# A change to a kernel

A Trainium2 kernel in raw Bass. Each change is traced through the code before it is run; then its result is given, and at the end why.

## The inputs

From the reference program:

~~~python
D_MODEL = 1024
BATCH = 1
SEQ = 512
DEPTH = 1
CHUNK = 64
Q_BLOCK = 128
DA_HEADS = 4
DA_HEAD_DIM = 64
DA_WIDTH = DA_HEADS * 2 * DA_HEAD_DIM
SB_HEADS = 8
SB_HEAD_DIM = 64
SB_WIDTH = SB_HEADS * SB_HEAD_DIM
MIX_WIDTH = DA_WIDTH + SB_WIDTH
IN_WIDTH = 3 * DA_WIDTH + 3 * SB_WIDTH
REL_BUCKETS = 32
REL_MAX_DIST = 128
N_GROUPS = 4
EXPERTS_PER_GROUP = 8
N_EXPERTS = N_GROUPS * EXPERTS_PER_GROUP
TOP_K = 2
EXPERT_HIDDEN = 512
MOE_BLOCK = 256
EPS = 1e-6
CTX_LEN = 256
GRID_W = 64
FOURIER_GROUPS = 4
FOURIER_GROUP_DIM = 128
FOURIER_WIDTH = FOURIER_GROUPS * FOURIER_GROUP_DIM
MLA_HEADS = 8
QK_NOPE_DIM = 64
QK_ROPE_DIM = 32
V_HEAD_DIM = 64
Q_LORA_RANK = 256
KV_LORA_RANK = 128
MIX_WIDTH_2 = FOURIER_WIDTH + MLA_HEADS * V_HEAD_DIM
KV_COL = FOURIER_WIDTH + Q_LORA_RANK
IN_WIDTH_2 = FOURIER_WIDTH + Q_LORA_RANK + KV_LORA_RANK + QK_ROPE_DIM
D_FF = -(-8 * D_MODEL // (3 * 256)) * 256
ROPE_BASE = 10000.0
NORM_EPS = 1e-6
_drawn_inputs = setup_inputs
def setup_inputs(seed=0):
    out = dict(first_inputs(seed))
    for name, value in second_inputs(seed + 1).items():
        if name != "x":
            out[name + "_2"] = value
    return out
def setup_inputs(seed=0):
    import zlib
    import numpy as np
    out = dict(_drawn_inputs(seed))
    spreads = {}
    factors = {'qn_g': 2.677,
     'kn_g': 3.153,
     'lam_q1': 62.068,
     'sb_out_g': 2.824,
     'b_router_g': 53.608,
     'b_router_e': 6.544,
     'ctx_2': 3.155,
     'g_q_a_2': 8.0,
     'g_kv_a_2': 2.978,
     'lam_k2': 2.77,
     'subln_g': 4.071,
     'g_ffn': 2.86,
     'b_ada_2': 3.83,
     'g_post_mix_2': 4.877,
     'g_pre_ffn_2': 3.261,
     'g_post_ffn_2': 4.54}
    for name, (base, spread) in spreads.items():
        noise = np.random.default_rng([zlib.crc32(name.encode()), seed]).standard_normal(out[name].shape)
        drawn = base * np.exp(spread * noise) if base else spread * noise
        out[name] = __import__('jax').numpy.asarray(drawn.astype(out[name].dtype))
    for name, factor in factors.items():
        out[name] = (out[name] * factor).astype(out[name].dtype)
    return out
~~~

## The kernel

This version passes the check below. Parts that the changes do not touch are left out, as marked.

~~~python
from contextlib import ExitStack
import numpy as np
import concourse.bass as bass
from concourse import mybir
F32 = mybir.dt.float32
F32R = mybir.dt.float32r
SBUF_BYTES = 229376
I32 = mybir.dt.int32
ALU = mybir.AluOpType
ACT = mybir.ActivationFunctionType
AX = mybir.AxisListType.X
EPS = 1e-6
NSLOT = 5
SLOT = 4096
CAP = 64
NE = 32
NOVF = 15
NTILE = NE + NOVF
NCOL = NTILE + 1
NOBODY = 99999.0
NEG = -1e30
LN_EXP = 6
PROJ = (3, 4, 5, 2, 0, 1)
N_PARAM = 927
C_ID, C_BLK, C_ONE, C_NTRI, C_NONE, C_STRI, C_REV, C_IOTA, C_IE, C_THR, C_PERM, C_I99, C_THH, C_FOLD, C_TOK, C_END = (
    0, 128, 256, 384, 512, 640, 768, 896, 1024, 1056, 1064, 1192, 1200, 1208, 1272, 1276)
class Steps:
    def __init__(self, e, sem):
        self.e, self.sem, self.n = e, sem, 0
    def __call__(self, ins):
        self.n += 1
        ins.then_inc(self.sem, 1)
        self.e.wait_ge(self.sem, self.n)
def bc(a, n):
    return a.unsqueeze(len(a.shape)).to_broadcast(list(a.shape) + [n])
def mid(a, n):
    return a.unsqueeze(1).to_broadcast([a.shape[0], n, a.shape[1]])
def each(a):
    return a.unsqueeze(1).unsqueeze(1).to_broadcast([128, 2, 4, 32])
def mm(e, o, l, r, first, last):
    return e.matmul(o, l, r, start=first, stop=last, skip_group_check=True)
def acc(e, o, pairs):
    for k, (l, r) in enumerate(pairs):
        m = mm(e, o, l, r, k == 0, k == len(pairs) - 1)
    return m
def three(e, o, lh, ll, rh, rl, first, last):
    mm(e, o, lh, rh, first, False)
    mm(e, o, lh, rl, False, False)
    return mm(e, o, ll, rh, False, last)
def program(nc, I, out):
    ctx = ExitStack()
    with ctx:
        body(nc, ctx, I, out)
def body(nc, ctx, I, out):
    base, end = {}, [-(-(SBUF_BYTES - nc.sbuf_bytes_remaining) // 32) * 32]
    def sb(name, shape, dt=F32):
        base[name] = end[0]
        end[0] += -(-4 * int(np.prod(shape[1:])) // 32) * 32
        assert end[0] <= SBUF_BYTES
        return nc.alloc_sbuf_tensor_at(name, shape, dt, offset=base[name])
    def again(name, shape, on, at=0):
        return nc.alloc_sbuf_tensor_at(name, shape, F32R, offset=base[on] + 4 * at)
    def sem(name):
        return ctx.enter_context(nc.semaphore(name))
    ring = sb("ring", [128, NSLOT, SLOT])
    X = sb("X", [128, 4, 1024])
    B1 = sb("B1", [128, 4096])
    B23 = sb("B23", [128, 12288])
    B2, B3 = B23[:, 0:4096], B23[:, 4096:12288]
    TO = sb("TO", [128, 4096])
    TMP = sb("TMP", [128, 4096])
    CST = sb("CST", [128, C_END])
    PRM = sb("PRM", [128, N_PARAM + 320])
# ... lines 74 to 79 stand in the diff
    tdram = nc.dram_tensor("table", (CAP * NCOL, 2), F32, kind="Internal").ap()
    xndram = nc.dram_tensor("xnormed", (512, 1024), F32, kind="Internal").ap()
    bdram = nc.dram_tensor("biasrow", (4, 640), F32, kind="Internal").ap()
    ident = CST[:, C_ID:C_ID + 128]
    blk = CST[:, C_BLK:C_BLK + 128]
    ones = CST[:, C_ONE:C_ONE + 128]
    ntri = CST[:, C_NTRI:C_NTRI + 128]
    none = CST[:, C_NONE:C_NONE + 128]
    stri = CST[:, C_STRI:C_STRI + 128]
    rev = CST[:, C_REV:C_REV + 128]
    iota = CST[:, C_IOTA:C_IOTA + 128]
    iexp = CST[:, C_IE:C_IE + 32]
    thr, thh = CST[:, C_THR:C_THR + 7], CST[:, C_THH:C_THH + 7]
    i99 = CST[:, C_I99:C_I99 + 8]
    perm = CST[:, C_PERM:C_PERM + 128]
    tok = CST[:, C_TOK:C_TOK + 4]
    fold, fold_t = (CST[:, C_FOLD + 32 * k:C_FOLD + 32 * k + 32] for k in range(2))
    at = [0]
    def prm(n):
        at[0] += n
        assert at[0] <= N_PARAM + 320
        return PRM[:, at[0] - n:at[0]]
    g_attn, g_ffn, g_pre, g_pref, g_post, g_postf = (prm(8) for _ in range(6))
    qg, kg, sbg, slg, kvg = (prm(1) for _ in range(5))
    qag = prm(2)
    bada = prm(48)
    cc = prm(16).rearrange("p (k r) -> p k r", r=2)
    lam = prm(256)
    brt = prm(36)
    WR = prm(512).rearrange("p (c n) -> p c n", c=8)
    RB = prm(4)[0:32, :]
    assert at[0] == N_PARAM
    MOD = prm(96).rearrange("p (k r) -> p k r", r=2)
    Am = prm(16).rearrange("p (k r) -> p k r", r=2)
    Af = prm(8)
    GPm, GPf = prm(8), prm(8)
    ss, rs = prm(4), prm(4)
    sso, rso = prm(16), prm(16)
    nlam = prm(1)
    lt = prm(4)
    mx, nm, zz, rz = (prm(6) for _ in range(4))
    S = prm(8).rearrange("p (j t) -> p j t", j=2)
    small = prm(64)
    epsc = prm(1)
    incl = prm(32)
    xn = B1[:, :].rearrange("p (t n) -> p t n", t=4)
    junk, JX = TMP[:, 0:1024], TMP[:, 1024:2048]
    OHB = TMP[0:32, 3072:3712]
    brs = B3[0:4, 6144:6784]
    HH, HL = (again(n, [128, 8, 512], o) for n, o in (("HH", "B23"), ("HL", "TO")))
    dq, dk, sq, sk = (B3[:, 2048 * m:2048 * m + 2048].rearrange("p (m n) -> p m n", m=4) for m in range(4))
    dv = B1[:, 0:2048].rearrange("p (t n) -> p t n", t=4)
    sv = B1[:, 2048:4096].rearrange("p (t n) -> p t n", t=4)
    INIT = B1[0:64, 0:2 * NCOL].rearrange("p (n w) -> p n w", w=2)
    ADA_AT = {1: 0, 4: 1, 6: 2, 9: 3, 11: 4, 13: 5}
    SK_BANKS, DV_BANKS = (4, 5, 6, 3), (4, 5, 6, 3)
    UH, UL = ([again(f"{n}{k}", [128, 1024], "ring", SLOT * 3 + 2048 * k + a) for k in range(2)] for n, a in (("UH", 0), ("UL", 1024)))
    NORM = [ring[:, 0, 1280:1792], LW[:, 0:512]]
    TB = TO[:, 0:2048].rearrange("p (h n) -> p h n", h=4)
    SSQ = B2[:, 3584:4096]
    OD = TO[:, 2048:4096].rearrange("p (t n) -> p t n", t=4)
    CS = MISC[:, 0:256].rearrange("p (k r) -> p k r", r=32)
    lj, jk = MISC[:, 256:320], MISC[:, 320:448]
    ce = small[:, 0:16].rearrange("p (k r) -> p k r", r=2)
    AD = [TMP[:, 2048 + 512 * g:2560 + 512 * g] for g in range(2)] + [B2[:, 2048 + 512 * g:2560 + 512 * g] for g in range(2)]
    Z0 = small[:, 32:48]
    E = [[TMP[:, 1024 * k + 512 * j:1024 * k + 512 * j + 512] for j in range(2)] for k in range(3)]
    WT = [TMP[:, 3072 + 512 * k:3584 + 512 * k] for k in range(2)]
    DA = [(qt, h) for qt in (3, 2, 1, 0) for h in range(4)]
    oT = B3[:, 4096:6144].rearrange("p (m n) -> p m n", m=4)
    LP = [TMP[:, 1280 * k:1280 * k + 1280] for k in range(2)]
    AE = [TMP[:, 2560:3840], ring[:, 4, 2560:3840], ring[:, 0, 0:1280]]
    LH = [again(f"LH{k}", [128, 1280], "ring", SLOT * 4 + 1280 * k) for k in range(2)]
    LL = [again(f"LL{k}", [128, 1280], "TMP", 1280 * k) for k in range(2)]
    TRI = again("TRI", [128, 256], "TMP", 3840)
    ntr, nor = TRI[:, 0:128], TRI[:, 128:256]
    off = [0, 512, 896, 1152]
    grp = [(0, 512), (512, 896), (896, 1280)]
    split = [(0, 512), (512, 896), (896, 1152)]
    blocks = [[0], [1], [2, 3]]
    odv = TO[:, 2048:4096].rearrange("p (g n) -> p g n", n=128)
# ... lines 161 to 164 left out
    h2T = B3[:, 0:4096].rearrange("p (c n) -> p c n", c=8)
# ... lines 166 to 181 left out
    hcT = TO[:, 0:2048].rearrange("p (c n) -> p c n", c=8)
    crows = TO[:, 2048:4096].rearrange("p (t n) -> p t n", t=2)
# ... lines 184 to 201 left out
    WX = [B3[:, 0:4096], B2, ring[:, 3, :]]
# ... lines 203 to 215 left out
    DR = [B2[:, 128 * k:128 * k + 128] for k in range(4)]
    FT = B3[:, 0:1281]
    FCOS, FSIN = [FT[:, 257 * k:257 * k + 257] for k in range(2)], [FT[:, 514 + 255 * k:769 + 255 * k] for k in range(2)]
    FMID = FT[0:1, 1024:1281]
    CW, SW = B3[:, 2048:2560], B3[:, 2560:3072]
    Vv = B3[:, 4352:7424].rearrange("p (t n) -> p t n", t=6)
    KV = B3[:, 7424:7936]
    catT = B2.rearrange("p (c n) -> p c n", c=8)
    RC, RSn = TMP[:, 3072:3584], TMP[:, 3584:4096]
    qa = TO[:, 0:1024].rearrange("p (m n) -> p m n", m=2)
    QSQ, qden = [TMP[:, 0:512], TMP[:, 512:1024]], TMP[:, 0:512]
    QB = [ring[0:96, 3, 512 * h:512 * h + 512] for h in range(8)]
    KB = [ring[0:96, 4, 768 * h:768 * h + 768] for h in range(5)] + [TO[0:96, 1024 + 768 * h:1792 + 768 * h] for h in range(3)]
    KR = KB[0][64:96, :]
    KVc = ring[:, 4, 3840:4096]
    kraw_c, kraw = TO[:, 3328:3584], TO[:, 3584:4096]
    RT = LW[:, 0:512]
    KSQ, KDEN = TMP[:, 1024:1536], TMP[:, 1536:2048]
    xr, ur = TMP[:, 0:512], TMP[:, 512:1024]
    gpm = TO[:, 0:1024]
    gpf = TMP[:, 3072:4096]
    DG = [B2[:, 2048 + 512 * n:2560 + 512 * n] for n in range(4)]
    UT = [TMP[:, 0:512], TMP[:, 2048:2560]]
    UO = [TMP[:, 2560:2816], TMP[:, 2816:3072]]
    AG, FS = [TMP[:, 512:1024], TMP[:, 1024:1536]], TMP[:, 1536:2048]
    AM = [B3[0:1, 1408:1536], B3[0:1, 1536:1664]]
    PT = [B[:, 0:3072].rearrange("p (k n) -> p k n", k=6) for B in (B1, B3)]
    E2 = [TMP[:, 768 * k:768 * k + 768] for k in range(3)]
    sc = 96.0 ** -0.5
    yt = TMP[:, 1024:2048]
    XH, XL = (again(n, [128, 8, 512], "ring", SLOT * k) for n, k in (("XH", 3), ("XL", 4)))
    WH = [again(f"WH{k}", [128, 2048], o, 0) for k, o in enumerate(("B1", "TO"))]
    WL = [again(f"WL{k}", [128, 2048], o, 2048) for k, o in enumerate(("B1", "TO"))]
    xn3 = B3[:, 4096:8192].rearrange("p (t n) -> p t n", t=4)
    HF = [TMP[:, 2048 + 256 * k:2304 + 256 * k] for k in range(4)]
    aT = B23[:, 0:11264].rearrange("p (f n) -> p f n", f=22)
    SG = [TMP[:, 2048 + 512 * k:2560 + 512 * k] for k in range(2)]
    items, I_PROJ, I_ADA = [], [], {}
    for n in range(24):
        if n % 4 == 0:
            I_PROJ.append(len(items))
            items.append(I["w_in"][PROJ[n // 4]])
        if n in ADA_AT:
            I_ADA[ADA_AT[n]] = len(items)
            items.append(I["w_ada_2"][ADA_AT[n]])
    for b in range(6, 12):
        I_ADA[b] = len(items)
        items.append(I["w_ada_2"][b])
    ada_of = {i: b for b, i in I_ADA.items()}
    I_WO = len(items)
    items += [I["w_o"][h] for h in range(2)]
    I_EXP = len(items)
    use = []
    for x in range(NE):
        use += [(x, 0), (x, 1)]
        if 2 <= x < NE - 2 and x % 2 == 0:
            use += [(x - 2, 2), (x - 2, 3)]
    use += [(NE - 4, 2), (NE - 4, 3), (None, None), (NE - 2, 2), (NE - 2, 3)]
    item_of = {u: I_EXP + n for n, u in enumerate(use)}
    for x, part in use:
        if x is None:
            items.append(I["w_in_2"][:, 0:3328])
        elif part < 2:
            items.append(I["w13"][2 * x + part])
        else:
            items.append(I["w2"].rearrange("e p (h n) -> h e p n", h=2)[part - 2, x:x + 2].rearrange("r p n -> p r n"))
    i1 = item_of[None, None]
    iw, i0 = len(items), len(items) + 1
    items += [I["w_b_2"], I["w_in_2"][:, 3328:7424]]
    I_OUT = len(items)
    items += [I["w_out_2"][h] for h in range(2)]
    I_GU = len(items)
    items += [I["w_gu_2"][b] for b in range(11)]
    I_DN = len(items)
    items += [I["w_down_2"][:, 4096 * b:min(4096 * b + 4096, 22528)] for b in range(6)]
    turns = []
    for x in range(NE):
        turns += [(x, 0), (x, 1)]
        if 2 <= x < NE - 2 and x % 2 == 0:
# ... lines 295 to 303 stand in the diff
        if i < I_EXP:
# ... lines 305 to 317 stand in the diff
            freed[k] = order[i]
        before.append(max([j for j in range(i) if where[j] == k], default=None))
        where.append(k)
        count[k] += 16
        landed.append(count[k])
# ... lines 323 to 329 stand in the diff
    W1, W0 = slot(i1, 8, 416), slot(i0, 8, 512)
    WQ = slot(iw, 2, 768)
    WKV = slot_at(iw, 1536, 2560)
# ... lines 333 to 339 stand in the diff
        sem(n) for n in ("prm_in", "cst_in", "ohb_in", "brow_out", "tbr_in", "zero_out"))
    x_sq, xs_act = sem("x_sq"), sem("xs_act")
    eps_set, zero_set, x_rstd, xn_act, xn_dve, qg_set, brow_mm, brow_cp = (
        sem(n) for n in ("eps_set", "zero_set", "x_rstd", "xn_act", "xn_dve", "qg_set", "brow_mm", "brow_cp"))
    xT_mm, hT_hi, hT_lo, proj_hi, proj_lo, proj_mm = (
        sem(n) for n in ("xT_mm", "hT_hi", "hT_lo", "proj_hi", "proj_lo", "proj_mm"))
    dn_act, dn_mm, dqk_out, dv_out, sq_out, sk_out, sv_out = (
        sem(n) for n in ("dn_act", "dn_mm", "dqk_out", "dv_out", "sq_out", "sk_out", "sv_out"))
    tb_set, lam_dot, lam_exp, lam_set, cs_exp, cs_set = (
        sem(n) for n in ("tb_set", "lam_dot", "lam_exp", "lam_set", "cs_exp", "cs_set"))
    da_r, da_q = sem("da_r"), sem("da_q")
    da_s, da_max, da_exp, da_w, da_T, da_wt, da_o, od_out = (
        sem(n) for n in ("da_s", "da_max", "da_exp", "da_w", "da_T", "da_wt", "da_o", "od_out"))
    ada_mm, ada_row, ada_T, ada_mod, mod_set = (sem(n) for n in ("ada_mm", "ada_row", "ada_T", "ada_mod", "mod_set"))
    tri_set, sb_z, sb_log, sb_relu, sb_lsel, sb_split, sb_s, sb_exp, sb_asel, sb_o, sb_oT = (
        sem(n) for n in ("tri_set", "sb_z", "sb_log", "sb_relu", "sb_lsel", "sb_split", "sb_s", "sb_exp", "sb_asel", "sb_o", "sb_oT"))
    sbn_act, sbn_mm, sbn_out, od_sq, od_rs, od_nrm, od_T, od_hi, od_lo, so_hi, so_lo = (
        sem(n) for n in ("sbn_act", "sbn_mm", "sbn_out", "od_sq", "od_rs", "od_nrm", "od_T", "od_hi", "od_lo", "so_hi", "so_lo"))
    wo_hi, wo_lo, wo_mm, x1 = (sem(n) for n in ("wo_hi", "wo_lo", "wo_mm", "x1"))
    h2_sq, h2_rs, h2_T, h2c_act, h2c_dve, h2n, lg_mm, lg_cp, lg_T, rt_step, ms_set, rank_mm, s0_set = (
        sem(n) for n in ("h2_sq", "h2_rs", "h2_T", "h2c_act", "h2c_dve", "h2n", "lg_mm", "lg_cp", "lg_T", "rt_step", "ms_set", "rank_mm", "s0_set"))
    eg_sub, e2_sub, eg_exp, gate_set, si_set = (sem(n) for n in ("eg_sub", "e2_sub", "eg_exp", "gate_set", "si_set"))
    oh_set, ga_mm, ga_xt, up_mm, up_sl, up_hg, hg_T, ht_cp, dn_mm2, yh_set, yl_set = (
        sem(n) for n in ("oh_set", "ga_mm", "ga_xt", "up_mm", "up_sl", "up_hg", "hg_T", "ht_cp", "down_mm", "yh_set", "yl_set"))
    tbl_out, tbl_in, idx_set, xn_out, xg_zero, row_set, cm_mm, cm_add = (
        sem(n) for n in ("tbl_out", "tbl_in", "idx_set", "xn_out", "xg_zero", "row_set", "cm_mm", "cm_add"))
    xg_in, pair_set = sem("xg_in"), sem("pair_set")
    up_half, dn_half, tail_mm, xo_sq = (sem(n) for n in ("up_half", "dn_half", "tail_mm", "xo_sq"))
    cleared = sem("cleared")
    ctx_in, cr_act, cr_dve, cT_mm, cT_dve = (sem(n) for n in ("ctx_in", "cr_act", "cr_dve", "cT_mm", "cT_dve"))
    cx_mm, cx_act, cx_dve = (sem(n) for n in ("cx_mm", "cx_act", "cx_dve"))
    go_dve, go_pe, go_act, ov_dve, ov_pe, ov_act, ov_wa, ov_wb, ov_w2, ov_step, ov_done = (
        sem(n) for n in ("go_dve", "go_pe", "go_act", "ov_dve", "ov_pe", "ov_act", "ov_wa", "ov_wb", "ov_w2", "ov_step", "ov_done"))
    spent = x_in + [prm_in, cst_in, ohb_in, brow_out, tbr_in, zero_out, eps_set, x_rstd, x_sq, xs_act, xn_act, xn_dve, qg_set, brow_mm, brow_cp,
                    xT_mm, hT_hi, hT_lo, proj_hi, proj_lo, proj_mm, dn_act, dn_mm, dqk_out, dv_out, sq_out, sk_out, sv_out,
                    tb_set, lam_dot, lam_exp, lam_set, cs_exp, cs_set, da_s, da_max, da_exp, da_w, da_q, da_r, da_T, da_wt, da_o, od_out,
                    ada_mm, ada_row, ada_T, ada_mod, tri_set, sb_z, sb_log, sb_relu, sb_lsel, sb_split, sb_s, sb_exp,
                    sb_asel, sb_oT, sbn_act, sbn_mm, sbn_out, od_sq, od_rs, od_nrm, od_T, od_hi, od_lo, so_hi, so_lo, wo_hi, x1,
                    sb_o, wo_lo, wo_mm, h2_sq, h2_rs, h2_T, h2c_act, h2c_dve, lg_mm, lg_cp, lg_T]
    again_ = iter(spent)
    ft_in, rope_in, out_done = (next(again_) for n in ("ft_in", "rope_in", "out_done"))
    xo_act, xo_T, hT_dve, hT_act = (next(again_) for n in ("xo_act", "xo_T", "hT_dve", "hT_act"))
    qa_mm, qa_act, qa_dve, qn_mm, kv_mm, kr_act, kvn_act, kvn_mm, kvn_dve = (
        next(again_) for n in ("qa_mm", "qa_act", "qa_dve", "qn_mm", "kv_mm", "kr_act", "kvn_act", "kvn_mm", "kvn_dve"))
    qr_mm, q_dve, q_act, kr_mm, kr_dve, pos_mm, pos_act, pos_dve, tu_mm, tu_dve = (
        next(again_) for n in ("qr_mm", "q_dve", "q_act", "kr_mm", "kr_dve", "pos_mm", "pos_act", "pos_dve", "tu_mm", "tu_dve"))
    v_mm, v_act, k_mm, k_dve, k_act, kr_pool = (next(again_) for n in ("v_mm", "v_act", "k_mm", "k_dve", "k_act", "kr_pool"))
    dg_set, sp_mm, sp_cp, cw_mm, cw_cp, fi_mm, fi_cp, eo_set, fc_mm, fc_cp, ft_mm, ft_cp, fo_cp = (
        next(again_) for n in ("dg_set", "sp_mm", "sp_cp", "cw_mm", "cw_cp", "fi_mm", "fi_cp", "eo_set", "fc_mm", "fc_cp", "ft_mm", "ft_cp", "fo_cp"))
    ml_s, ml_max, ml_e, ml_n, ml_T, ml_pt, ml_o, ml_cat = (
        next(again_) for n in ("ml_s", "ml_max", "ml_e", "ml_n", "ml_T", "ml_pt", "ml_o", "ml_cat"))
    wout_mm, gm_act, gm_dve, x3_act, x3n = (next(again_) for n in ("wout_mm", "gm_act", "gm_dve", "x3_act", "x3n"))
    h3_T, h3_act, h3_dve, h3_hi, h3_lo = (next(again_) for n in ("h3_T", "h3_act", "h3_dve", "h3_hi", "h3_lo"))
    gu_last, last_mm, gf_u = (sem(n) for n in ("gu_last", "last_mm", "gf_u"))
    ws_hi, ws_lo, gu_mm, sg_act, at_dve, as_hi, as_lo, down_mm, gf_act, gf_dve = (
        next(again_) for n in ("ws_hi", "ws_lo", "gu_mm", "sg_act", "at_dve", "as_hi", "as_lo", "ffn_down_mm", "gf_act", "gf_dve"))
    def consumed(j):
        if j in ada_of:
            return ada_mm, ada_of[j] + 1
        if j < I_WO:
            return proj_lo, 4 * I_PROJ.index(j) + 4
        if j < I_EXP:
            return wo_lo, 4 * (j - I_WO) + 4
        if j < I_OUT and j in (i1, iw, i0):
            return (kv_mm, 2) if j == i1 else (k_mm, 4) if j == iw else (fi_mm, 4)
        if j < I_OUT:
            x, part = use[j - I_EXP]
            return (up_half, up_mm, dn_half, dn_mm2)[part], x // 2 + 1 if part >= 2 else x + 1
        if j < I_GU:
            return wout_mm, 8
        if j < I_DN:
            return ws_lo, 2 * (j - I_GU) + 2
        return ws_lo, 22 + 2 * (j - I_DN) + 2
    def passes(step):
        def go(e):
            n = e.alloc_register("passes")
            e.reg_load(n, SMI[0:1, 8:9])
            with e.If_ne(n, 0):
                with e.Fori(0, e.snap(n, min_val=1, max_val=NOVF)):
                    step(e)
        return go
    def sp_pass(e):
        for s in (go_dve, go_pe, go_act):
            e.sem_inc(s, 1)
        e.wait_ge(ov_dve, 1)
        x = e.value_load(icell[:, 0:1], min_val=0, max_val=NE - 1)
        for h, w_in in enumerate((ov_wa, ov_wb)):
            e.dma_start(WX[h], I["w13"].rearrange("(e h) p n -> h e p n", h=2)[h, bass.ds(x, 1)].rearrange("e p n -> p (e n)")).then_inc(w_in, 16)
        e.dma_start(WX[2], I["w2"][bass.ds(x, 1)].rearrange("e p n -> p (e n)")).then_inc(ov_w2, 16)
        e.wait_ge(ov_dve, 6)
        for s in (ov_dve, ov_pe, ov_act, ov_wa, ov_wb, ov_w2):
            e.sem_clear(s)
    def sync(e):
        def load(i):
            n = items[i].shape[1:]
            to = slot_at(i, 0, n[0]) if len(n) == 1 else slot_at(i, 0, 4096).rearrange("p (r n) -> p r n", r=2)
            e.dma_start(to, items[i]).then_inc(slot_in[where[i]], 16)
        for t in range(4):
            e.dma_start(X[:, t, :], I["x"][0, 128 * t:128 * t + 128, :]).then_inc(x_in[t], 16)
        e.dma_start(slot_at(0, 0, 1024), items[0][:, 0:1024]).then_inc(unit0_in, 16)
        e.dma_start(PRM[:, 0:N_PARAM], I["PRM"]).then_inc(prm_in, 16)
        e.dma_start(slot_at(0, 1024, 4096), items[0][:, 1024:4096]).then_inc(slot_in[where[0]], 16)
        for i in range(1, 4):
            load(i)
        e.wait_ge(brow_cp, 2)
        e.dma_start(bdram, brs).then_inc(brow_out, 16)
        e.wait_ge(brow_out, 16)
        for i in range(4, I_ADA[8]):
            e.wait_ge(*consumed(before[i]))
            load(i)
        e.wait_ge(proj_mm, 24)
        for h in range(4):
            e.dma_start(TB[:, h, :], bass.AP(tensor=bdram.tensor, offset=640 * h, ap=[[1, 128], [1, 512]])).then_inc(tbr_in, 16)
        e.wait_ge(sb_o, 4)
# ... lines 454 to 474 stand in the diff
                    e.sem_clear(s)
                e.nop().then_inc(cleared, 1)
            if i == I_EXP + 72:
                e.wait_ge(*consumed(last_in_TO))
                e.dma_start(crows, I["ctx_2"][0].rearrange("(t p) n -> p t n", p=128)).then_inc(ctx_in, 16)
            e.wait_ge(*consumed(before[i]))
            load(i)
        e.wait_ge(dn_mm2, NE // 2 - 1)
        e.wait_ge(si_set, 1)
# ... lines 484 to 489 stand in the diff
            e.wait_ge(*consumed(before[i]))
            load(i)
        for k in range(4):
            for c, n in ((slice(0, 1024), 2),) if k < 3 else ((slice(0, 512), 1), (slice(512, 1024), 2)):
                e.wait_ge(gf_dve, 2 * k + n)
                e.dma_start(out[0, 128 * k:128 * k + 128, c], X[:, k, c]).then_inc(out_done, 16)
        e.wait_ge(out_done, 16 * 5)
    def gpsimd(e):
        e.wait_ge(xT_mm, 8)
        e.memset(INIT[:, :, 0], NOBODY).then_inc(zero_set, 1)
        e.memset(INIT[:, :, 1], 0.0).then_inc(zero_set, 1)
        def select(d):
            return e.affine_select(out=d, in_=d, compare_op=ALU.is_gt, fill=0.0, base=0, pattern=[[1, 128]], channel_multiplier=-1)
        for i in range(9):
            for g in (2, 1, 0):
                if i < 8:
                    e.wait_ge(sb_relu, 3 * i + 3 - g)
                    for c in blocks[g]:
                        select(LP[i % 2][:, off[c]:off[c] + 128]).then_inc(sb_lsel, 1)
                if i >= 1:
                    e.wait_ge(sb_exp, 3 * (i - 1) + 3 - g)
                    for c in blocks[g]:
                        select(AE[(i - 1) % 3][:, off[c]:off[c] + 128]).then_inc(sb_asel, 1)
        e.wait_ge(si_set, 1)
        e.wait_ge(gate_set, 2)
        for k in range(4):
            for j in range(2):
                e.indirect_dma_start(out=tdram, out_offset=bass.IndirectOffsetOnAxis(ap=SI[:, j, k:k + 1], axis=0),
                                     in_=SRC[:, k, j, :], in_offset=None).then_inc(tbl_out, 16)
        e.wait_ge(idx_set, 1)
        e.wait_ge(xn_out, 16)
        for p in range(2, NE // 2):
            e.wait_ge(ga_mm, 2 * p)
            e.memset(XG, 0.0).then_inc(xg_zero, 1)
            e.wait_ge(xg_zero, p - 1)
            e.indirect_dma_start(out=XG, out_offset=None, in_=xndram, in_offset=bass.IndirectOffsetOnAxis(ap=IDX[:, p:p + 1], axis=0),
                                 bounds_check=511, oob_is_err=False).then_inc(xg_in, 16)
        e.wait_ge(cleared, 1)
        e.wait_ge(kr_dve, 3)
        e.wait_ge(cx_dve, 3)
        e.wait_ge(qa_dve, 2)
        for h in range(1, 8):
            e.tensor_copy(KB[h][64:96, :], KR).then_inc(kr_pool, 1)
    def pe_pass(e):
        e.wait_ge(go_pe, 1)
        e.sem_clear(go_pe)
        e.wait_ge(ht_cp, NE)
        e.wait_ge(cm_add, 4 * NE - 8)
        e.wait_ge(ov_dve, 1)
        for c in range(8):
            m = acc(e, P[0][:, 64 * c:64 * c + 64], [(xn[:, i, 128 * c:128 * c + 128], OX[0][:, i, :]) for i in range(4)])
        m.then_inc(ov_pe, 1)
        for k in range(4):
            for d in range(2):
                m = mm(e, P[5][64 * d:64 * d + 64, 128 * k:128 * k + 128], OGX[:, k, :], ident, True, True)
        m.then_inc(ov_pe, 1)
        e.wait_ge(ov_dve, 2)
        e.wait_ge(ov_wa, 16)
        e.wait_ge(ov_wb, 16)
        for c in range(8):
            for j, r in enumerate((64, 0)):
                m = mm(e, P[2][r:r + 64, :], XX[:, c, :], WXU[c // 4][:, j, c % 4, :], c == 0, c == 7)
        m.then_inc(ov_pe, 1)
        e.wait_ge(ov_dve, 3)
        for f in range(4):
            m = e.transpose(P[4][:, 64 * f:64 * f + 64], HX[:, 128 * f:128 * f + 128], ident[0:64, 0:64])
        m.then_inc(ov_pe, 1)
        e.wait_ge(ov_dve, 4)
        e.wait_ge(ov_w2, 16)
        for f in range(4):
            for h in range(2):
                m = mm(e, P[6][64 * h:64 * h + 64, :], TX[:, f, :], WX2[:, h, f, :], f == 0, f == 3)
        m.then_inc(ov_pe, 1)
        e.wait_ge(ov_dve, 5)
        e.wait_ge(ov_act, 2)
        for k in range(4):
            for h in range(2):
                m = mm(e, P[2 * k + h], OGT[64 * h:64 * h + 64, 128 * k:128 * k + 128], YX[64 * h:64 * h + 64, :], True, True)
        m.then_inc(ov_pe, 1)
    def tensor(e):
# ... lines 570 to 579 left out
        def ada_product(b):
            w, o = slot(I_ADA[b], 8, 512), P[7 if b < 6 else 5]
# ... lines 582 to 586 left out
            e.wait_ge(slot_in[where[I_ADA[b]]], landed[I_ADA[b]])
# ... lines 588 to 596 left out
        for n in range(16):
            kind, u = n // 4, n % 4
            hi, lo = UH[n % 2][:, :], UL[n % 2][:, :]
            if kind < 2:
                hi, lo = (w.rearrange("p (c n) -> p c n", c=8) for w in (hi, lo))
# ... lines 602 to 606 left out
                for c in range(8):
# ... lines 608 to 611 left out
                    m = three(e, P[SK_BANKS[u] if kind else n], hi[:, c, :], lo[:, c, :], HH[:, c, :], HL[:, c, :], c == 0, c == 7)
# ... lines 613 to 618 left out
            else:
                hi, lo = (w.rearrange("p (c n) -> p c n", c=2) for w in (hi, lo))
# ... lines 621 to 625 left out
                for k in range(4):
# ... lines 627 to 632 left out
                    for c in range(2):
                        q = slice(128 * k, 128 * k + 128)
                        m = three(e, P[k if kind == 2 else DV_BANKS[k]], HH[:, 2 * u + c, q], HL[:, 2 * u + c, q], hi[:, c, :], lo[:, c, :],
# ... lines 636 to 639 left out
        def place(i, c):
            lo = 256 if c == 3 else 0
            return P[3 * (i % 2) + min(c, 2)][:, lo:lo + 512 - 128 * c]
# ... lines 643 to 648 left out
        def projection(j):
            n = 16 + j
            hi, lo = (w[n % 2][:, :].rearrange("p (c n) -> p c n", c=8) for w in (UH, UL))
# ... lines 652 to 654 left out
            for c in range(8):
                m = three(e, P[6], hi[:, c, :], lo[:, c, :], HH[:, c, :], HL[:, c, :], c == 0, c == 7)
# ... lines 657 to 720 left out
        def out_part(n, k):
            h, u = WO[n]
            hi, lo = (w[n % 2][:, :].rearrange("p (c n) -> p c n", c=2) for w in (UH, UL))
# ... lines 724 to 735 left out
            for c in range(2):
                q = slice(128 * k, 128 * k + 128)
                m = three(e, P[WO_BANKS[h][k]], rh[:, 2 * (u % 2) + c, q], rl[:, 2 * (u % 2) + c, q], hi[:, c, :], lo[:, c, :],
# ... lines 739 to 859 left out
        def down_pair(p, h):
            i = item_of[2 * p, 2 + h]
            w = slot_at(i, 0, 4096).rearrange("p (r f n) -> p r f n", r=2, f=4)
            e.wait_ge(slot_in[where[i]], landed[i])
# ... lines 864 to 896 left out
        for x in range(NE):
# ... lines 898 to 903 left out
            e.wait_ge(slot_in[where[i]], landed[i])
            for c in range(8):
# ... lines 906 to 909 left out
                if c == 4:
                    e.wait_ge(slot_in[where[j]], landed[j])
# ... lines 912 to 961 left out
        e.wait_ge(slot_in[where[i1]], landed[i1])
# ... lines 963 to 975 left out
        e.wait_ge(slot_in[where[iw]], landed[iw])
# ... lines 977 to 1071 left out
        e.wait_ge(slot_in[where[i0]], landed[i0])
# ... lines 1073 to 1114 left out
        for i in range(35):
# ... lines 1116 to 1140 left out
            if i in (32, 33):
                h = i - 32
                e.wait_ge(slot_in[where[I_OUT + h]], landed[I_OUT + h])
# ... lines 1144 to 1234 left out
    def scalar(e):
# ... lines 1236 to 1259 left out
        def proj_high(n):
            w, u = slot(I_PROJ[n // 4], 8, 512), n % 4
            src = w[:, 2 * u:2 * u + 2, :] if n // 4 in (2, 3) else w[:, :, 128 * u:128 * u + 128]
            if n < 4:
                src = slot(I_PROJ[0], 8, 128, 1024 * u)
            if n == 0:
                e.wait_ge(unit0_in, 16)
            elif u == 0 or n == 1:
                e.wait_ge(slot_in[where[I_PROJ[n // 4]]], landed[I_PROJ[n // 4]])
# ... lines 1269 to 1291 left out
        def logs(i, g):
            lo, hi = grp[g]
            d, n = LP[i % 2][:, lo:hi], 9 * i + 3 * (2 - g)
# ... lines 1295 to 1297 left out
            e.activation(d, P[3 * (i % 2) + g][:, 0:hi - lo], ACT.Abs).then_inc(sb_log, 1)
# ... lines 1299 to 1302 left out
        def exps(y, g):
            lo, hi = grp[g]
# ... lines 1305 to 1307 left out
            e.activation(AE[y % 3][:, lo:hi], P[3 * (y % 2) + g][:, 0:hi - lo], ACT.Exp).then_inc(sb_exp, 1)
# ... lines 1309 to 1334 left out
        def wo_high(n):
            h, u = WO[n]
            if n % 4 == 0:
                e.wait_ge(slot_in[where[I_WO + h]], landed[I_WO + h])
# ... lines 1339 to 1342 left out
            e.activation(UH[n % 2][:, :].rearrange("p (c n) -> p c n", c=2), slot(I_WO + h, 8, 512)[:, 2 * u:2 * u + 2, :],
# ... lines 1344 to 1434 left out
        for x in range(NE):
            if x == 24:
                ln_exp_table()
                e.wait_ge(ctx_in, 16)
                for k in range(2):
                    e.activation(TO[:, 0:1024], crows[:, k, :], ACT.Square, accum_out=sso[:, k:k + 1]).then_inc(cr_act, 1)
# ... lines 1441 to 1594 left out
        def ffn_high(n):
            if n < 22:
                i = I_GU + n // 2
                src = slot(i, 16, 128, 2048 * (n % 2))
            else:
                i = I_DN + (n - 22) // 2
                src = slot(i, 2, 1024, 2048 * (n % 2))
            if n % 2 == 0:
                e.wait_ge(slot_in[where[i]], landed[i])
# ... lines 1604 to 1705 left out
    def vector(e):
# ... lines 1707 to 1719 left out
        def proj_low(n):
            w, u = slot(I_PROJ[n // 4], 8, 512), n % 4
            src = w[:, 2 * u:2 * u + 2, :] if n // 4 in (2, 3) else w[:, :, 128 * u:128 * u + 128]
            if n < 4:
                src = slot(I_PROJ[0], 8, 128, 1024 * u)
            hi, lo = (x[n % 2][:, :].rearrange("p (c n) -> p c n", c=src.shape[1]) for x in (UH, UL))
            e.wait_ge(proj_hi, n + 1)
            minus(lo, src, hi).then_inc(proj_lo, 1)
# ... lines 1728 to 1781 left out
        for i in range(10):
            for g in (2, 1, 0):
                if i < 8:
                    k, (lo, hi), (a, b) = i % 2, grp[g], split[g]
                    d, n = LP[k][:, lo:hi], 3 * i + 2 - g
                    e.wait_ge(sb_log, 3 * n + 3)
                    e.scalar_tensor_tensor(out=d, in0=P[3 * k + g][:, 0:hi - lo], scalar=0.0, in1=d, op0=ALU.max,
# ... lines 1789 to 1824 left out
        def wo_low(n):
            h, u = WO[n]
            hi, lo = (x[n % 2][:, :].rearrange("p (c n) -> p c n", c=2) for x in (UH, UL))
            e.wait_ge(wo_hi, n + 1)
            minus(lo, slot(I_WO + h, 8, 512)[:, 2 * u:2 * u + 2, :], hi).then_inc(wo_lo, 1)
# ... lines 1830 to 2213 left out
        def ffn_low(n):
            if n < 22:
                src = slot(I_GU + n // 2, 16, 128, 2048 * (n % 2))
            else:
                src = slot(I_DN + (n - 22) // 2, 2, 1024, 2048 * (n % 2))
            hi, lo = (w[n % 2][:, :].rearrange("p (c n) -> p c n", c=src.shape[1]) for w in (WH, WL))
            e.wait_ge(ws_hi, n + 1)
            minus(lo, src, hi).then_inc(ws_lo, 1)
# ... lines 2222 to 2303 left out
    c[:, C_IE:C_IE + 32] = np.arange(32)[None, :]
    c[:, C_THR:C_THR + 7] = CAP * np.arange(1, 8)[None, :]
    c[:, C_THH:C_THH + 7] = CAP * np.arange(1, 8)[None, :] - 0.5
    c[:, C_I99:C_I99 + 8] = np.arange(8)[None, :] - 99
    for i in range(128):
        h = (i // 8) % 2
        c[i + 8 if h == 0 else i - 8, C_PERM + i] = -1 if h == 0 else 1
    c[:, C_TOK:C_TOK + 4] = p[:, None] + 128 * np.arange(4)[None, :]
    c[:, C_FOLD:C_FOLD + 32] = np.tile(np.eye(32), (4, 1))
    c[:, C_FOLD + 32:C_FOLD + 64] = np.tile(c[0:32, C_PERM:C_PERM + 32], (4, 1))
    rel = np.arange(640) - 511
    n = np.abs(rel)
    nf = np.maximum(n, 1).astype(f)
    large = 8 + (np.log(nf / f(8)) / f(np.log(16.0)) * f(8)).astype(np.int32)
    bucket = np.where(rel > 0, 16, 0) + np.where(n < 8, n, np.minimum(large, 15))
    ohb = (np.arange(32)[:, None] == bucket[None, :]).astype(f)
    ohb[:, :639] = ohb[:, 638::-1].copy()
    q = np.arange(512)
    a = 2 * np.pi * (np.outer(q[:257], q[:257]) % 512) / 512
    cos, sin = (np.cos(a) / 256).astype(f), (np.sin(a) / 256).astype(f)
    ft = np.zeros((128, 1281), f)
    for k in range(2):
        ft[:, 257 * k:257 * k + 257] = cos[128 * k:128 * k + 128]
        ft[:, 514 + 255 * k:769 + 255 * k] = sin[128 * k:128 * k + 128, 1:256]
    ft[0, 1024:1281] = cos[256]
    inv = f(10000.0) ** (-np.arange(8, dtype=f) / f(8))
    rope = np.zeros((32, 1024), f)
    for i in range(32):
        pos = (q // 64 if i < 16 else q % 64).astype(f)
        ang = pos * inv[i % 8]
        rope[i, 0:512], rope[i, 512:1024] = np.cos(ang), np.sin(ang)
    return {"CST": c, "OHB": ohb, "FT": ft, "ROPE": np.tile(rope, (4, 1))}
_INS = ["x", "ctx_2"]
def packed(a):
    def cols(v):
        return v.reshape(-1, 128).T
    def twice(v):
        return np.concatenate([v.reshape(-1), v.reshape(-1)])[:, None]
    def every(*vs):
        v = np.concatenate([v.reshape(-1) for v in vs])
        return np.broadcast_to(v[None, :], (128, v.size))
    rb = np.zeros((128, 4), a["rel_bias"].dtype)
    rb[0:32] = a["rel_bias"]
    wr = np.zeros((1024, 64), a["w_router_g"].dtype)
    wr[:, 0:4], wr[:, 4:36] = a["w_router_g"][0], a["w_router_e"][0]
    return np.ascontiguousarray(np.concatenate([
        cols(a["g_attn"]), cols(a["g_ffn"]), cols(a["g_pre_mix_2"]), cols(a["g_pre_ffn_2"]), cols(a["g_post_mix_2"]),
        cols(a["g_post_ffn_2"]), twice(a["qn_g"]), twice(a["kn_g"]), twice(a["sb_out_g"]), cols(a["subln_g"]),
        cols(a["g_kv_a_2"]), cols(a["g_q_a_2"]), cols(a["b_ada_2"]),
        np.stack([cols(a["c_2"]), cols(a["c_ctx_2"])], axis=2).reshape(128, 16),
        every(a["lam_q1"], a["lam_k1"], a["lam_q2"], a["lam_k2"]), every(a["b_router_g"], a["b_router_e"]),
        wr.reshape(8, 128, 64).transpose(1, 0, 2).reshape(128, 512), rb], axis=1))
def tiles(w, n):
    k, m = w.shape
    return np.ascontiguousarray(w.reshape(k // 128, 128, m // n, n).transpose(2, 1, 0, 3).reshape(m // n, 128, k // 128 * n))
def parted(w, n):
    h = w.reshape(w.shape[0], 8, -1)
    return np.concatenate([h[..., :n].reshape(w.shape[0], -1), h[..., n:].reshape(w.shape[0], -1)], axis=1)
def weights(a):
    gu = np.concatenate([tiles(a[n][0], 128)[:, :, None] for n in ("w_gate_2", "w_up_2")], axis=2)
    w_in_2, w_f = a["w_in_2"][0], a["w_fourier_2"][0]
    turn = 2 * np.pi * np.outer(np.arange(128), np.arange(128)) / 128
    f_c = np.concatenate([np.cos(turn), np.sin(turn)], axis=1).astype(w_f.dtype)
    w13 = np.stack([np.concatenate([tiles(w, 512) for w in a[n][0]]).reshape(NE, 128, 2, 2048) for n in ("w1", "w3")], axis=3)
    w13 = np.ascontiguousarray(w13.transpose(0, 2, 1, 3, 4).reshape(2 * NE, 128, 4096))
    w_in = tiles(a["w_in"][0], 512)
    w_in[PROJ[0]] = w_in[PROJ[0]].reshape(128, 8, 4, 128).transpose(0, 2, 1, 3).reshape(128, 4096)
    return {
        "w_in": w_in, "w_ada_2": tiles(a["w_ada_2"][0], 512), "w_o": tiles(a["w_o"][0], 512),
        "w13": w13,
        "w2": np.ascontiguousarray(np.concatenate([tiles(w, 1024) for w in a["w2"][0]])
                                   .reshape(NE, 128, 4, 2, 512).transpose(0, 1, 3, 2, 4)).reshape(NE, 128, 4096),
        "w_in_2": np.concatenate([tiles(w_in_2[:, 512:928], 416)[0], tiles(w_in_2[:, 0:512], 512)[0]], axis=1),
        "w_b_2": np.concatenate([tiles(parted(a["w_q_b_2"][0], 64), 768)[0], tiles(parted(a["w_kv_b_2"][0], 64), 1024)[0],
                                 w_f.transpose(1, 0, 2).reshape(128, 512), f_c], axis=1),
        "w_out_2": tiles(a["w_out_2"][0], 512),
        "w_gu_2": np.ascontiguousarray(gu.reshape(11, 2, 128, 2048).transpose(0, 2, 1, 3).reshape(11, 128, 4096)),
        "w_down_2": tiles(a["w_down_2"][0], 1024)[0],
    }
# ... lines 2383 to 2389 stand in the diff
    host = {n: np.asarray(a) for n, a in inputs.items()}
    given.update(weights(host))
    given["PRM"] = packed(host)
    for n, a in given.items():
        arrays[f"in_{n}"] = a
        I[n] = nc.dram_tensor(f"in_{n}", a.shape, mybir.dt.from_np(a.dtype), kind="ExternalInput").ap()
    out = nc.dram_tensor("out_0", (1, 512, 1024), F32, kind="ExternalOutput").ap()
    program(nc, I, out)
    r = _run(nc, [arrays], core_ids=[0])
    return r.results[0]["out_0"]
~~~

## The check

Each version is built for the chip and then run in the instruction-level simulator with its race detector on. The run must end, and the outputs must be finite and agree with the reference within bounds. A version can fail by a data race, a semaphore race, a deadlock, NaN or inf, wrong values, a read of memory that it has not written, or a refusal by the build. The simulator fills memory that was never written with NaN and refuses most reads of bytes that still belong to an earlier tile. The race detector takes semaphore waits and drains, with what follows from them, as order. Queue order serves between TensorE's matmuls and transposes, except in the row-tile case below; on another engine it does not order a compute instruction's write after an earlier compute instruction's read, whatever the distance. It also counts as data races, when nothing orders them, two engines on one PSUM bank and 32-partition quadrant, reads included; two matmuls from different row tiles of one tiling mode into one bank and quadrant; and two Pool instructions in which different Q7 cores both read or both write the same 16 partitions, the cores being counted from each operand's start partition. A wait on an engine's compute instruction covers its earlier compute instructions. Most reads of SBUF or PSUM bytes last written under another tensor's name are refused, padding included.

## Change 1, to the kernel above

~~~diff
--- before.py
+++ after.py
@@ -74,6 +74,7 @@
     LW = sb("LW", [128, 512])
     SMI = sb("SMI", [128, 28], I32)
     MISC = sb("MISC", [128, 448])
+    MORE = sb("MORE", [128, SLOT])
     ps = ctx.enter_context(nc.psum_tensor("ps", [128, 8, 512], F32))
     psf = ps[:, :, :].rearrange("p b n -> p (b n)")
     P = [ps[:, b, :] for b in range(8)]
@@ -295,9 +296,9 @@
             turns += [(x - 2, 2), (x - 2, 3)]
     turns += [(NE - 4, 2), (NE - 4, 3), (NE - 2, 2), (NE - 2, 3), (None, None)]
     order = {item_of[u]: n for n, u in enumerate(turns)}
-    FIRST_SLOTS, LAST_SLOTS, LEAVE_TO = [1, 2, 0, 4, NSLOT + 2, NSLOT + 1, 3, NSLOT], (1, 2), I_EXP + 61
+    FIRST_SLOTS, LAST_SLOTS, LEAVE_TO = [NSLOT + 3, 1, 2, 0, 4, NSLOT + 2, NSLOT + 1, 3, NSLOT], {i1: NSLOT + 3, i1 + 1: 1, i1 + 2: 2, iw: 0, i0: 1}, I_EXP + 61
     where, before, landed = [], [], []
-    line_up, count = [], [0] * (NSLOT + 3)
+    line_up, count = [], [0] * (NSLOT + 4)
     early = [0, 1, 2, 4, 1, 0, 4, 1, 2, 4, 1, 2, 1, 2, 0, 4, 1, 2, 0, 4]
     freed = {}
     for i in range(len(items)):
@@ -305,13 +306,13 @@
             line_up = [early[i]]
         if i == I_EXP:
             line_up = FIRST_SLOTS
-        if I_EXP + 8 <= i < iw:
+        if I_EXP + 9 <= i < iw:
             line_up.sort(key=freed.get)
         if i == LEAVE_TO:
             line_up.remove(NSLOT + 2)
         if i == I_OUT:
             line_up = [where[i1], where[iw], where[i0]]
-        k = LAST_SLOTS[i - i0 - 1] if i >= i0 + 1 - len(LAST_SLOTS) and i <= i0 else line_up[0]
+        k = LAST_SLOTS.get(i, line_up[0])
         line_up.remove(k)
         line_up.append(k)
         if i in order:
@@ -323,7 +324,7 @@
     last_in_TO = max(j for j in range(len(items)) if where[j] == NSLOT + 2)
     def slot_at(i, lo, hi):
         k = where[i]
-        return ring[:, k, lo:hi] if k < NSLOT else (B3[:, 0:4096], B3[:, 4096:8192], TO)[k - NSLOT][:, lo:hi]
+        return ring[:, k, lo:hi] if k < NSLOT else (B3[:, 0:4096], B3[:, 4096:8192], TO, MORE)[k - NSLOT][:, lo:hi]
     def slot(i, n, cols, at=0):
         return slot_at(i, at, at + n * cols).rearrange("p (c n) -> p c n", c=n)
     ADA_DA = {i: 6 + i // 2 for i in range(0, 12, 2)}
@@ -333,7 +334,7 @@
     WF, FC = slot_at(iw, 2560, 3072), slot_at(iw, 3072, 3328)
     wv = WKV[:, 512:1024]
     WO2 = [slot(I_OUT + h, 8, 512) for h in range(2)]
-    slot_in = [sem(f"slot{k}_in") for k in range(NSLOT + 3)]
+    slot_in = [sem(f"slot{k}_in") for k in range(NSLOT + 4)]
     x_in = [sem(f"x{t}_in") for t in range(4)]
     unit0_in = sem("unit0_in")
     prm_in, cst_in, ohb_in, brow_out, tbr_in, zero_out = (
@@ -454,21 +455,22 @@
         e.wait_ge(dn_mm, 8)
         load(I_ADA[8])
         load(I_ADA[9])
-        for i in range(I_ADA[10], I_EXP + 2):
+        for i in range(I_ADA[10], I_EXP):
             e.wait_ge(*consumed(before[i]))
             load(i)
-        for i in range(I_EXP + 2, I_EXP + 4):
+        load(I_EXP)
+        for i in range(I_EXP + 1, I_EXP + 5):
             e.wait_ge(*consumed(before[i]))
             load(i)
         e.wait_ge(wo_mm, 32)
-        load(I_EXP + 4)
         load(I_EXP + 5)
         load(I_EXP + 6)
+        load(I_EXP + 7)
         e.wait_ge(lg_mm, 1)
-        load(I_EXP + 7)
+        load(I_EXP + 8)
         e.wait_ge(h2n, 4)
         e.dma_start(xndram.rearrange("(t p) n -> p t n", p=128), xn).then_inc(xn_out, 16)
-        for i in range(I_EXP + 8, i0 + 1):
+        for i in range(I_EXP + 9, i0):
             if i == I_EXP + 48:
                 e.wait_ge(up_mm, 12)
                 for s in spent:
@@ -484,6 +486,8 @@
         passes(sp_pass)(e)
         e.nop().then_inc(ov_done, 1)
         e.dma_start(FT, I["FT"]).then_inc(ft_in, 16)
+        e.wait_ge(*consumed(before[i0]))
+        load(i0)
         e.wait_ge(tail_mm, 16)
         e.dma_start(TMP[:, 3072:4096], I["ROPE"]).then_inc(rope_in, 16)
         for i in range(I_OUT, len(items)):
@@ -2383,7 +2387,7 @@
 def kernel(**inputs):
     import concourse.bacc as _bacc
     from concourse.bass_utils import run_bass_kernel_spmd as _run
-    nc = _bacc.Bacc("TRN2", target_bir_lowering=False, num_devices=1)
+    nc = _bacc.Bacc("TRN2", target_bir_lowering=False, num_devices=1, dynamic_dma_scratch_size=2048)
     arrays, I = {}, {}
     given = {n: np.ascontiguousarray(inputs[n]) for n in _INS}
     given.update(constants())
~~~

### Trace

1. The diff in order.
- MORE, [128, 4096] F32, is added after MISC, before PSUM is taken.
- FIRST_SLOTS gains slot 8 at its front. LAST_SLOTS becomes a dict for i1..i0. `count` gets 9 entries.
- Sorting by `freed` starts at I_EXP+9. `k = LAST_SLOTS.get(i, line_up[0])`.
- `slot_at` maps 8 to MORE. `slot_in` gets 9 semaphores.
- In `sync`, the load groups around wo_mm, lg_mm and h2n shift by one item. The main loop stops before i0, and i0 is loaded after the pass and FT.
- The Bacc constructor gets `dynamic_dma_scratch_size=2048`.

2. Space, in bytes per partition: ring 81920, X 16384, B1 16384, B23 49152, TO 16384, TMP 16384, CST 5104 rounded to 5120, PRM 4988 rounded to 4992, LW 2048, SMI 128, MISC 1792. That is 210688. MORE adds 16384, giving 227072. The limit 229376 leaves 2304 for what lies below `end[0]`. The scratch takes 2048, so 256 remain for whatever else the builder reserves. The printed code does not show that reserve. The total fits if it is at most 256 bytes; this stays a small risk.

3. Is a 2048-byte scratch enough for the Pool DMAs? The Trainium skill's hang page warns of too many descriptors for the Pool queue's carveout. The DMA page gives 16 bytes per descriptor and rings over 16 partitions. The gather into XG is indexed by `IDX[:, p:p + 1]`, 128 rows, so about 8 data descriptors plus one per engine. The eight table scatters are about 72 per engine if all are outstanding. A 2048-byte ring row holds 128. Even 128 descriptors in one row take exactly 2048 bytes. No overflow is visible, though the builder's own formula is not printed.

4. Item numbers. Projections and ada blocks 0 to 5 fill items 0..11, ada 6..11 are 12..17, I_WO = 18, I_EXP = 20. `use` has 64 + 28 + 5 = 97 entries, so i1 = 114, (30,2) = 115, (30,3) = 116, iw = 117, i0 = 118, I_OUT = 119. `early` has 20 entries and is unchanged, so items 0..19 keep their slots.

5. First expert items: 20→8, 21→1, 22→2, 23→0, 24→4, 25→7 (TO), 26→6 (B3 high), 27→3, 28→5 (B3 low). At 29 every one of the nine slots has a `freed` value, so the sort has no None key. `order[i]` is i-20 up to 113, so the sort is a plain rotation of period 9.

6. Are the early loads guarded? `load(I_EXP)` has no wait; MORE has no earlier user, so nothing races. Items 21..24 wait for consumed(16), (17), (18), (19): ada_mm 11, ada_mm 12, wo_lo 4, wo_lo 8, the guards for slots 1, 2, 0, 4. After `e.wait_ge(wo_mm, 32)` items 25, 26, 27 go to TO, B3 high and ring 3, whose earlier contents are done with by then (OD on TO, UH/UL on ring 3). After `lg_mm` item 28 goes to B3 low, where h2T lives. The shift by one matches the inserted slot exactly.

7. Middle trips. Item 29 returns to slot 8 and waits up_half 1, so landed 16 is reached before the second DMA on that semaphore. At i = 68 the sync engine waits `up_mm` 12, needing items up to 53; 67 are loaded. The `spent` list is the same, and later waits use up_half, up_mm, dn_half and dn_mm2, none of them in it.

8. LEAVE_TO = 81. Slot 7 holds indices with (i-20) % 9 == 5, last i = 79, which is (20,1). `last_in_TO` = 79 gives up_mm 21. At i = 92 the sync engine waits for that, then loads crows. Does that block expert 21's up products? They need only items below 92, all loaded. Scalar waits ctx_in only at x = 24, item 90. No cycle. TensorE reads earlier TO items first, so up_mm 21 covers them.

9. Last rotation, period 8, from 81: 3, 5, 8, 1, 2, 0, 4, 6. Thus 105→3, 106→5, 107→8, 108→1, 109→2, 110→0, 111→4, 112→6, 113→3. Then the dict: 114→8, 115→1, 116→2, 117→0, 118→1. Every named slot is in `line_up`, so `remove` succeeds. before[114] = 107 (29,1): up_mm 30. before[115] = 108: up_half 31. before[116] = 109: up_mm 31. before[117] = 110: up_half 32. All are up products whose weights are loaded by 111. Items 112 and 113 wait for pair 26, with everything through (31,1) resident. No load waits for something behind it.

10. The overflow pass writes WX into B3 low, B2 and ring 3. Slot 5 last held 106 (29,0). Ring 3 last held 113, which is (28,3), consumed at dn_mm2 15. The question is whether the pass may start earlier. `e.wait_ge(dn_mm2, NE // 2 - 1)` is 15, exactly that count, so it closes. Pending weights for pair 30 sit in slots 1 and 2, i1 in MORE, iw in slot 0: none touched by WX.

11. The moved i0. before[118] = 115 (30,2), giving dn_half 16. Loading it before the pass could deadlock, since `pe_pass` waits cm_add 120, short of the last pair; now it follows the pass. After it, `sync` waits tail_mm 16 and loads ROPE. Could dn_half 16 need ROPE or a later item? Its weights 115 and 116 are already issued, FT and ov_done are ahead, and the first printed TensorE wait for i0 comes after those for i1 and iw. The exact place of down pair 15 is left out, yet no printed dependency runs backwards.

12. Later tenants: KB and KVc use ring 4, last held by 111 (31,1); QB uses ring 3, last held by 113; Vv uses B3 high, last held by 112. All of these finish before the last down pair on TensorE's ordered queue. FT in B3 low follows the pass. XH/XL take rings 3 and 4, and slot 2 has no later item.

13. I_OUT on: `line_up` = [8, 0, 1]. Item 119 waits kv_mm 2 (i1), 120 waits k_mm 4 (iw), 121 waits fi_mm 4 (i0). The rest rotate over three slots with ws_lo waits. MORE is plain F32 SBUF, readable by every engine used, and i1's 3328 columns fit. A count of the printed semaphores gives about 156, below 256.

14. Weighing: no unguarded reuse, cycle or unwritten read was found. The riskiest new access is i0's DMA into slot 1 over (30,2), closed by `e.wait_ge(*consumed(before[i0]))`. The remaining doubt is a build refusal over the 256 spare bytes or the smaller scratch. The forecast is a pass.

Verdict before the run: it passes the check (chance of passing: 84 in 100).

### Result

The version passed the check. It also gave the right result on a Trainium2 chip.

## Why change 1 passed

A near version deadlocked:

~~~text
DeadlockException: Deadlock detected!
simulate(): machine quiescent with 5 timeline(s) still parked — deadlock:
  Core 0: PE waits for SP, SP waits for PE.
  The program has branches, so an instruction said to be still to come may never run.
  Core 0: PE is stuck at I-7900 (EventSemaphore, just before kernel.py:41): ov_done (Sem252) is 0 and must be >= 1. SP I-476 (EventSemaphore, just before kernel.py:488) would add 1, but comes 29 instructions after I-423, where SP is stuck.
  Core 0: SP is stuck at I-423 (DMACopy, kernel.py:437): down_mm (Sem216) is 15 and must be >= 16. PE I-7942 (Matmult, kernel.py:41) would add 1, but comes 37 instructions after I-7900, where PE is stuck.
[cut]
~~~

From that version to this one:

~~~diff
--- before.py
+++ after.py
@@ -297,5 +297,5 @@
     turns += [(NE - 4, 2), (NE - 4, 3), (NE - 2, 2), (NE - 2, 3), (None, None)]
     order = {item_of[u]: n for n, u in enumerate(turns)}
-    FIRST_SLOTS, LAST_SLOTS, LEAVE_TO = [NSLOT + 3, 1, 2, 0, 4, NSLOT + 2, NSLOT + 1, 3, NSLOT], (1, 2), I_EXP + 61
+    FIRST_SLOTS, LAST_SLOTS, LEAVE_TO = [NSLOT + 3, 1, 2, 0, 4, NSLOT + 2, NSLOT + 1, 3, NSLOT], {i1: NSLOT + 3, i1 + 1: 1, i1 + 2: 2, iw: 0, i0: 1}, I_EXP + 61
     where, before, landed = [], [], []
     line_up, count = [], [0] * (NSLOT + 4)
@@ -313,5 +313,5 @@
         if i == I_OUT:
             line_up = [where[i1], where[iw], where[i0]]
-        k = LAST_SLOTS[i - i0 - 1] if i >= i0 + 1 - len(LAST_SLOTS) and i <= i0 else line_up[0]
+        k = LAST_SLOTS.get(i, line_up[0])
         line_up.remove(k)
         line_up.append(k)
@@ -471,5 +471,5 @@
         e.wait_ge(h2n, 4)
         e.dma_start(xndram.rearrange("(t p) n -> p t n", p=128), xn).then_inc(xn_out, 16)
-        for i in range(I_EXP + 9, i0 + 1):
+        for i in range(I_EXP + 9, i0):
             if i == I_EXP + 48:
                 e.wait_ge(up_mm, 12)
@@ -487,4 +487,6 @@
         e.nop().then_inc(ov_done, 1)
         e.dma_start(FT, I["FT"]).then_inc(ft_in, 16)
+        e.wait_ge(*consumed(before[i0]))
+        load(i0)
         e.wait_ge(tail_mm, 16)
         e.dma_start(TMP[:, 3072:4096], I["ROPE"]).then_inc(rope_in, 16)
~~~

The easiest break is the tail of the weight loads around the overflow pass. PE waits for `ov_done` before the last down pair, so nothing SP issues before `e.nop().then_inc(ov_done, 1)` may wait for that pair.

In the near version `LAST_SLOTS` is `(1, 2)`. `line_up[0]` puts items 114, 115, 116 in slots 5, 8, 1, and iw (117) is forced into slot 1. So `before[117]` is 116, which is (30, 3), and `consumed` gives `dn_mm2` 16. That matches the message: SP needs down_mm (15) to be 16, and the `Matmult` that would add it stands 37 instructions after PE's stop on ov_done. The message names no item, but only (30, 3) gives `dn_mm2` 16 and only iw comes next in its slot, so the load is iw's.

Here `{i1: NSLOT + 3, i1 + 1: 1, i1 + 2: 2, iw: 0, i0: 1}` sends iw to slot 0, where `before[117]` is 110, (31, 0), `up_half` 32: an up product. i0, which the near version put in slot 2 behind (30, 1), here follows (30, 2) in slot 1 and needs `dn_half` 16, so `range(I_EXP + 9, i0)` drops it and `load(i0)` comes after the `ov_done` increment. i1 also moves from slot 5, B3 low, which `WX[0]` overwrites, to MORE; that harm was not run. The deciding rule, that a wait must not need what its own later increment releases, comes from the code and the message.

The trace in hindsight. The forecast was right. Steps 9 and 11 decided it: the recount confirms slots 8, 1, 2, 0, 1 for items 114 to 118, and the waits `up_mm` 30, `up_half` 31, `up_mm` 31, `up_half` 32, `dn_half` 16.

Step 8 errs in "expert 21's up products": (20, 1) gives `up_mm` 21, the product of x = 20; (21, 0) and (21, 1) are items 82 and 83. The conclusion stands.

Step 13 also errs in giving all the rest `ws_lo` waits: items 122 and 123 follow the `w_out_2` items 119 and 120 and wait for `wout_mm` 8; `ws_lo` waits begin with item 124. No cycle comes of it. Step 13's "about 156" counts right, but its ease is unsupported: ov_done is the 153rd printed name and already Sem252, so the last is likely 255.

Steps 2 and 3 rested on an unprinted reserve and ring formula. The pass settles both the 2304-byte fit and the smaller scratch; the chip run was right too. Step 11 guessed the place of the last down pair; the message confirms it.

To carry over. When a load moves to another slot or past a handshake, recompute which item held that slot before, and check that its consumer does not wait for an increment the same queue issues only after the load.
